# A change to a kernel

A Trainium2 kernel in raw Bass. Each change is traced through the code before it is run; then its result is given, and at the end why.

## The inputs

From the reference program:

~~~python
D_MODEL = 1024
BATCH = 1
SEQ = 1024
DEPTH = 1
MIX_WIDTH = D_MODEL
POOL_WINDOWS = (2, 4, 8, 16)
N_POOL_GROUPS = 4
POOL_WIDTH = D_MODEL // 4
POOL_GROUP = POOL_WIDTH // N_POOL_GROUPS
CONV_WIDTH = D_MODEL // 4
CONV_HEADS = 4
CONV_K = 3
HEAD_DIM = 64
N_Q_HEADS = (D_MODEL // 2) // HEAD_DIM
N_KV_HEADS = 2
GQA_GROUP = N_Q_HEADS // N_KV_HEADS
Q_WIDTH = N_Q_HEADS * HEAD_DIM
KV_WIDTH = N_KV_HEADS * HEAD_DIM
WINDOW = 128
BLOCK = 128
IN_SIZES = (POOL_WIDTH, CONV_WIDTH, CONV_WIDTH, CONV_WIDTH, Q_WIDTH, KV_WIDTH, KV_WIDTH)
IN_WIDTH = POOL_WIDTH + 3 * CONV_WIDTH + Q_WIDTH + 2 * KV_WIDTH
D_FF = 2816
EPS = 1e-6
NEG_INF = -1e30
kernel_name = "hybrid_pool_conv_swa_sink_block"
_drawn_inputs = setup_inputs
def setup_inputs(seed: int = 0) -> dict:
    key = jax.random.key(seed)
    ks = jax.random.split(key, 16)
    f32 = jnp.float32
    def nrm(k, shape, scale):
        return jax.random.normal(k, shape, f32) * scale
    def gain(k, width):
        return 1.0 + 0.1 * jax.random.normal(k, (DEPTH, width), f32)
    return {
        "x": nrm(ks[0], (BATCH, SEQ, D_MODEL), 1.0),
        "norm_mix_pre": gain(ks[1], D_MODEL),
        "w_in": nrm(ks[2], (DEPTH, D_MODEL, IN_WIDTH), D_MODEL ** -0.5),
        "pool_w": nrm(ks[3], (DEPTH, N_POOL_GROUPS, POOL_GROUP, POOL_GROUP), POOL_GROUP ** -0.5),
        "pool_scale": gain(ks[4], POOL_WIDTH),
        "conv_w": nrm(ks[5], (DEPTH, CONV_K, CONV_WIDTH), CONV_K ** -0.5),
        "attn_sinks": nrm(ks[6], (DEPTH, N_Q_HEADS), 0.5),
        "w_o": nrm(ks[7], (DEPTH, MIX_WIDTH, D_MODEL), MIX_WIDTH ** -0.5),
        "norm_mix_post": gain(ks[8], D_MODEL),
        "norm_ffn_pre": gain(ks[9], D_MODEL),
        "ffn_w_up": nrm(ks[10], (DEPTH, D_MODEL, 2 * D_FF), D_MODEL ** -0.5),
        "ffn_conv_w": nrm(ks[11], (DEPTH, CONV_K, 2 * D_FF), CONV_K ** -0.5),
        "ffn_conv_b": nrm(ks[12], (DEPTH, 2 * D_FF), 0.02),
        "ffn_w_down": nrm(ks[13], (DEPTH, D_FF, D_MODEL), D_FF ** -0.5),
        "norm_ffn_post": gain(ks[14], D_MODEL),
    }
def setup_inputs(seed=0):
    import zlib
    import numpy as np
    out = dict(_drawn_inputs(seed))
    spreads = {}
    factors = {'attn_sinks': 8.0, 'ffn_conv_b': 3.532}
    for name, (base, spread) in spreads.items():
        noise = np.random.default_rng([zlib.crc32(name.encode()), seed]).standard_normal(out[name].shape)
        drawn = base * np.exp(spread * noise) if base else spread * noise
        out[name] = __import__('jax').numpy.asarray(drawn.astype(out[name].dtype))
    for name, factor in factors.items():
        out[name] = (out[name] * factor).astype(out[name].dtype)
    return out
~~~

## The kernel

This version passes the check below. Parts that the changes do not touch are left out, as marked.

~~~python
from contextlib import ExitStack
import concourse.bass as bass
import numpy as np
from concourse import mybir
F32 = mybir.dt.float32
F32R = mybir.dt.float32r
U32 = mybir.dt.uint32
ALU = mybir.AluOpType
ACT = mybir.ActivationFunctionType
AX = mybir.AxisListType
P = 128
SEQ = 1024
DM = 1024
KD = DM // P
NT = SEQ // P
HALF = 512
# ... lines 17 to 20 left out
HD = 64
NH = 8
EPS = 1e-6
QK_SCALE = HD ** -0.5
# ... lines 25 to 33 left out
UNIT = [(b, kv) for kv in range(2) for b in range(3)]
UNIT += [(b, kv) for b in range(3, NT) for kv in range(2)]
UNITS = len(UNIT)
# ... lines 37 to 51 left out
def build(nc, consts, x, norm_mix_pre, w_in, pool_w, pool_scale, conv_w, attn_sinks, w_o,
# ... lines 53 to 68 left out
    with ctx:
        def alloc(stack, name, shape, dt=F32):
            return stack.enter_context(nc.sbuf_tensor(name, shape, dt))
        def sem(name):
            return ctx.enter_context(nc.semaphore(name))
# ... lines 74 to 90 left out
        k_hi = alloc(h1, "k_hi", [P, 2, SEQ], F32R)
        k_lo = alloc(h1, "k_lo", [P, 2, SEQ], F32R)
        mix_pc = alloc(h1, "mix_pc", [P, NT, 4, P])
        q_parts = alloc(h1, "q_parts", [P, NT, NH, P], F32R)
        h1.close()
        h1b = ExitStack()
        alloc(h1b, "under_mix_att", [P, NT * KD * P])
        mix_att = alloc(h1b, "mix_att", [P, NT, 2, 4, P])
        h1b.close()
        h2 = ExitStack()
        h2hi = alloc(h2, "h2hi", [P, NT, KD, P], F32R)
        h2lo = alloc(h2, "h2lo", [P, NT, KD, P], F32R)
        h2.close()
        h3 = ExitStack()
        ffa = alloc(h3, "ffa", [P, 4, DM])
        ffb = alloc(h3, "ffb", [P, 4, DM])
        h3.close()
        alloc(ctx, "region_h", [P, 2 * NT * KD * P])
        x1 = ExitStack()
        hhi = alloc(x1, "hhi", [P, NT, KD, P], F32R)
        hlo = alloc(x1, "hlo", [P, NT, KD, P], F32R)
        wo_hi = hhi[:].rearrange("p t k c -> p t (k c)")
        wo_lo = hlo[:].rearrange("p t k c -> p t (k c)")
        xa = ExitStack()
        xin = alloc(xa, "xin", [P, 3, DM])
        hrow_a = alloc(xa, "hrow_a", [P, 2, DM])
        gain_t = alloc(xa, "gain_t", [P, KD])
        gain_rows = alloc(xa, "gain_rows", [P, P])
# ... lines 119 to 127 stand in the diff
        pool_d = alloc(xb_, "pool_d", [P, 2, SEQ])
        v_tok = alloc(xb_, "v_tok", [P, NT, P])
        pool_mat = alloc(xb_, "pool_mat", [P, 2, P])
        neg_big = alloc(xb_, "neg_big", [P, P])
        par_rows = alloc(xb_, "par_rows", [P, 2, P])
        xb_.close()
        xb2 = ExitStack()
        alloc(xb2, "under_conv", [P, 8 * HALF])
        gate_y = alloc(xb2, "gate_y", [P, SEQ])
# ... lines 137 to 144 stand in the diff
        mhi_odd = alloc(xc, "mhi_odd", [P, KD, P], F32R)
        mlo_odd = alloc(xc, "mlo_odd", [P, KD, P], F32R)
        hrow_c = alloc(xc, "hrow_c", [P, DM])
        mhi, mlo = (mhi_even, mhi_odd), (mlo_even, mlo_odd)
        xc.close()
        x1.close()
        x2_ = ExitStack()
        r_hi = [alloc(x2_, f"r_hi{i}", [P, 4, 4, P], F32R) for i in range(4)]
        r_lo = [alloc(x2_, f"r_lo{i}", [P, 4, 4, P], F32R) for i in range(4)]
        w2hi = alloc(x2_, "w2hi", [P, 2, DM], F32R)
        w2lo = alloc(x2_, "w2lo", [P, 2, DM], F32R)
        w_sums = alloc(x2_, "w_sums", [P, 4, HALF])
        yg = alloc(x2_, "yg", [P, 2, SEQ])
        yv = alloc(x2_, "yv", [P, 2, SEQ])
        x2_.close()
        x2w = ExitStack()
        alloc(x2w, "under_w_second", [P, 3 * 4 * HALF])
        w_second = alloc(x2w, "w_second", [P, 2, DM])
        x2w.close()
        x2a = ExitStack()
        alloc(x2a, "under_r_made", [P, 4 * 4 * HALF])
        r_full = [alloc(x2a, f"r_full{i}", [P, 4, HALF]) for i in range(4)]
        x2a.close()
        x3_ = ExitStack()
        dhi = alloc(x3_, "dhi", [P, 2, DM], F32R)
        dlo = alloc(x3_, "dlo", [P, 2, DM], F32R)
        x2f = alloc(x3_, "x2f", [P, NT, DM])
        x3_.close()
# ... lines 173 to 178 left out
        ps = ctx.enter_context(nc.psum_tensor("ps", [P, 8, HALF], F32))
        def banks(b, n=2):
            return ps[:, b:b + n, :].rearrange("p b c -> p (b c)")
        ident = cst[:, 0:P]
        free_gt = cst[:, P:2 * P]
        cur_ok = cst[:, 2 * P:3 * P]
        prev_ok = cst[:, 3 * P:4 * P]
# ... lines 186 to 246 left out
        p_turned = sem("probs_transposed")
        p_masked = sem("probs_masked")
        pv_done = sem("pv_done")
        pv_out = sem("pv_copied")
# ... lines 251 to 271 left out
        summed = sem("weight_sums_made")
        u_rounded = sem("weight_entries_rounded")
        u_split = sem("weight_entries_split")
        seven_done = sem("seven_products_done")
        kept = sem("partial_products_copied")
        folded = sem("partial_products_folded")
        yg_started = sem("gate_started")
        yv_started = sem("value_started")
        silu_done = sem("silu_done")
        up_freed = sem("up_convolved")
        act_ready = sem("act_ready")
        sum_ready = sem("act_sum_ready")
        d_rounded = sem("down_steps_rounded")
        d_split = sem("down_steps_split")
        step_done = sem("down_steps_done")
        bank_done = sem("down_banks_done")
        part_copied = sem("down_products_copied")
        part_added = sem("down_products_added")
        final = sem("out_tile_ready")
        dve_step = sem("dve_step")
        block = ctx.enter_context(nc.Block())
        use_of = [n + (n > 2) for n in range(NIN)]
        taken = [(ht_split, NT), (v_ready, 1), (k_ready, 2), (vt_ready, 1), (q_ready, 2),
                 (q_ready, 3), (q_ready, 4), (pool_in, 1), (pool_in, 2), (gate_in, 1), (conv_v, 1),
                 (mix_conv, 1), (gate_in, 2), (conv_v, 2)]
        def use_banks(m):
            return 4 if m == 2 else 2 * (m % 2)
        ALL_PROJECTED = NIN + 2
        def turn_banks(i):
# ... lines 301 to 306 stand in the diff
        def added(p):
            return 32 * len(range(HK + (HK + p) % 2, p + 1, 2))
        def buffer_saved(engine, p):
            engine.wait_ge(act_saved[p % 2], saved(p))
            if p >= HK:
                engine.wait_ge(act_added[p % 2], added(p))
        def sum_saved_of(engine, p):
            if p < HK:
                engine.wait_ge(sum_saved, 48 * (p + 1))
            else:
                engine.wait_ge(sum_added, 16 * (p + 1 - HK))
        def step_place(s, lo):
            at = s % DOWN_RING
            return (((w2lo if lo else w2hi), (wlo if lo else whi), (dlo if lo else dhi))[at // 2])[:, at % 2, :]
        def step_raw(s):
            return (DOWN0 + s + 2) % RAW
        def up_slot(n):
            return n % RAW if n < UP0 + 2 else (n + 2) % RAW
        def up_landed(engine, n):
            pair = (n - UP0) // 2
            if pair == 1:
                engine.wait_ge(second_in, 32)
            else:
                engine.wait_ge(landed[up_slot(n)], 16 * (n // RAW + 1 - (pair % 2)))
        def block_of(hi, i):
            tiles, ks = ((slice(4, 8), slice(0, 4)), (slice(4, 8), slice(4, 8)),
                         (slice(0, 4), slice(4, 8)))[i]
            return hi[:, tiles, ks, :]
        def entry(q, i, lo):
# ... lines 336 to 351 left out
        def _(sp):
# ... lines 353 to 370 left out
            def load_step(s):
# ... lines 372 to 388 left out
                near, far = slice(k * P, (k + 1) * P), slice((HK + k) * P, (HK + k + 1) * P)
# ... lines 390 to 413 left out
            def save_act(p):
                sp.wait_ge(act_ready, p + 1)
                rows, j = slice(p * P, (p + 1) * P), p % 2
                if p < HK:
                    sp.dma_start(act_dram[rows, 0:HALF], yv[:, j, 0:HALF]).then_inc(act_saved[j], 16)
                    sp.dma_start(r_dram[7][rows, :], yv[:, j, HALF:]).then_inc(act_saved[j], 16)
                    sp.wait_ge(sum_ready, p + 1)
                    for i in (5, 6, 4):
                        sp.dma_start(r_dram[i][rows, :], act_sum).then_inc(sum_saved, 16)
                else:
                    sp.dma_start(act_dram[rows, :], yv[:, j, :]).then_inc(act_saved[j], 16)
# ... lines 425 to 467 left out
            sp.wait_ge(pv_done, UNITS)
# ... lines 469 to 513 left out
            for t in range(4):
                for c in range(2):
                    cols = slice(c * HALF, (c + 1) * HALF)
# ... lines 517 to 522 left out
        def _(pool):
# ... lines 524 to 526 left out
            def root(i, seen):
                pool.wait_ge(squared, seen)
                pool.tensor_scalar(meansq[:, i:i + 1], sumsq[:, i:i + 1], 1.0 / DM, EPS,
                                   ALU.mult, ALU.add).then_inc(ms_ready, 1)
# ... lines 531 to 536 left out
            for g in range(4):
                h = HD * (g % 2)
                pool.dma_start(pool_mat[h:h + HD, g // 2, h:h + HD], pool_w[0, g])\
# ... lines 540 to 576 left out
            def add_act(p):
                k, j = p - HK, p % 2
                rows = slice(k * P, (k + 1) * P)
# ... lines 580 to 582 left out
                for i in (7, 6):
                    pool.dma_start(r_dram[i][rows, :], yv[:, j, HALF:], accum_op=ALU.add)\
                        .then_inc(act_added[j], 16)
                pool.wait_ge(sum_ready, p + 1)
                pool.dma_start(r_dram[4][rows, :], act_sum, accum_op=ALU.add).then_inc(sum_added, 16)
# ... lines 588 to 611 left out
        def _(act):
            def round_weight(base, q, hi, slot):
                n = base + RAW * q
                act.wait_ge(landed[base % RAW], 16 * (base // RAW + 1 + q))
                act.activation(hi[:, slot, :], wraw[:, base % RAW, :], ACT.Copy)\
# ... lines 617 to 628 left out
            def round_h(i, hi):
# ... lines 630 to 632 left out
                if NT <= i < NT + 4:
                    act.wait_ge(w_split, W_O0 + KD)
                    act.activation(r_raw[0][:, i - NT, :], ps[:, turn_banks(i)[0], :], ACT.Copy)
                act.activation(hi[:, i % NT, :, :].rearrange("p k c -> p (k c)"),
                               banks(*turn_banks(i)), ACT.Copy).then_inc(ht_rounded, 1)
# ... lines 638 to 645 left out
            for t in range(2, NT, 2):
                round_h(t, hhi)
                round_h(t + 1, hhi)
                if t + 2 < NT:
                    square_x(t + 2)
                    square_x(t + 3)
            def take(m):
                act.wait_ge(proj_done, m + 1)
                return banks(use_banks(m))
            round_ring(2)
            src = take(0)
            for kv in range(2):
                for e in range(2):
                    last = act.activation(k_hi[e * HD:(e + 1) * HD, kv, :],
                                          src[kv * HD:(kv + 1) * HD, :], ACT.Copy)
                last.then_inc(k_rounded, 1)
            act.activation(v_chan, take(1), ACT.Copy).then_inc(v_ready, 1)
            round_ring(3)
            def round_q(j):
                src = take(use_of[2 + j])
                for e in range(2):
                    act.activation(q_parts[0:HD, :, 2 * j + e, :],
                                   src[e * HD:(e + 1) * HD, :]
                                   .rearrange("p (b c) -> p b c", b=NT), ACT.Copy)\
                       .then_inc(q_rounded, 1)
            round_q(0)
            round_ring(4)
            round_q(1)
# ... lines 674 to 696 stand in the diff
                               ACT.Copy, scale=pool_sc(i)).then_inc(pool_out, 1)
            def evacuate(s):
                if s < 0:
                    round_q(3)
                elif s < 2:
                    if s == 0:
                        act.wait_ge(pads, 3)
                    else:
                        act.wait_ge(pool_ready, 1)
                    act.activation(pool_u[:, PAD:], take(7 + s), ACT.Copy).then_inc(pool_in, 1)
                elif s % 3 == 2:
                    if s == 2:
                        act.wait_ge(pool_ready, 2)
                    if s == 5:
                        act.wait_ge(mix_conv, 1)
                    act.activation(gate_y[:, :], take(7 + s), ACT.Copy).then_inc(gate_in, 1)
            def start_conv(c):
                act.wait_ge(conv_v, c + 1)
                act.activation(gate_y[:, :], conv_in[:, :], ACT.Copy,
# ... lines 716 to 722 stand in the diff
                    round_q(2)
                if u % 2 == 0:
                    if u >= 2 and u != 8:
                        evacuate(u // 2 - 2)
                    round_ring(SLOT0 + u // 2 + 1)
                if u == 11:
                    start_conv(0)
                exps(u)
                if u in POOL_SLOT:
                    copy_pooled(POOL_SLOT.index(u))
                if u == 8:
                    evacuate(2)
            def round_wo(k):
                round_weight(W_O0 + k, 0, wo_hi, k)
            def round_entry(q, i):
                pair = PLAIN + q
                before = 4 * q + i - RING
                if before >= 0:
                    act.wait_ge(seven_done, 7 * (before // 4) + ENTRY_LAST[before % 4])
                elif (4 * q + i) % RING >= 2:
                    act.wait_ge(up_done, 2 * PLAIN)
                if i in (0, 3):
                    n = UP0 + 2 * pair + (i == 3)
                    up_landed(act, n)
                    raw = raw_blocks(pair)
                    src = raw[:, 0:2, :] if i == 0 else raw[:, 3:4, :]
                else:
                    act.wait_ge(summed, 3 * q + (1 if i == 1 else 3))
                    src = w_sums[:, 0:2, :] if i == 1 else w_sums[:, 2:4, :]
                out = entry(q, i, False)
                act.activation(out[:, 0:1, :] if i == 3 else out, src, ACT.Copy)\
                   .then_inc(u_rounded, 1)
            def round_difference(i):
                if i == 2:
                    act.wait_ge(wo_done, NT)
                    act.wait_ge(first_taken, 4)
                elif i == 0:
                    act.wait_ge(r_taken, 4)
                else:
                    act.wait_ge(r_made, 1 + i)
                act.activation(r_hi[i][:, :, :, :].rearrange("p t k c -> p (t k c)"),
                               r_raw[i].rearrange("p t c -> p (t c)"),
                               ACT.Copy).then_inc(r_rounded, 1)
            def round_mix(t):
                if t >= 2:
                    act.wait_ge(wo_done, t - 1)
                act.activation(mhi[t % 2][:, 0:4, :], mix_pc[:, t, :, :], ACT.Copy)
# ... lines 770 to 776 stand in the diff
            act.wait_ge(pv_out, 5)
            act.wait_ge(p_turned, UNITS)
            round_mix(0)
            act.wait_ge(proj_done, ALL_PROJECTED - 1)
            round_wo(0)
            round_mix(1)
# ... lines 783 to 788 stand in the diff
                round_wo(k)
            round_ring(UP0)
            round_ring(UP0 + 1)
            act.wait_ge(mix_conv, 3)
            for t in range(NT):
                src = wo_bank(t)
                act.wait_ge(wo_done, t + 1)
                if t >= 2:
                    act.wait_ge(x2_saved[t % 2], 16 * (t // 2))
                act.activation(x2b[:, t % 2, :], banks(src), ACT.Square,
                               accum_out=sumsq[:, NT + 2 * t:NT + 2 * t + 1]).then_inc(squared, 1)
                if t + 2 < NT:
                    round_mix(t + 2)
                if t >= 1:
                    round_h(NT + t - 1, h2hi)
                act.wait_ge(x2_ready, t + 1)
                act.activation(hrow_c[:, :], x2b[:, t % 2, :], ACT.Square,
                               accum_out=sumsq[:, NT + 2 * t + 1:NT + 2 * t + 2])\
                   .then_inc(squared, 1)
            round_difference(2)
            act.wait_ge(hrow_ready, 2 * NT)
            round_entry(0, 0)
            round_h(2 * NT - 1, h2hi)
            def start_plain(p, val):
                act.wait_ge(up_done, 2 * p + val + 1)
                if val == 0:
                    act.activation(yg[:, p % 2, :], banks(4 * (p % 2)), ACT.Identity,
                                   bias=ffn_bias(p), scale=ffn_tap(2, p)).then_inc(yg_started, 1)
                else:
# ... lines 818 to 823 left out
            def keep(q, which):
# ... lines 825 to 833 left out
                act.activation(out, ps[:, (v0, g1, v0)[which], :], ACT.Copy).then_inc(kept, 1)
# ... lines 835 to 847 left out
            def round_step(s):
# ... lines 849 to 862 left out
                if i == NEGATED:
                    act.activation(hi[:, 0:HALF], raw[:, 0:HALF], ACT.Copy, scale=-1.0)
                    act.activation(hi[:, HALF:], raw[:, HALF:], ACT.Copy).then_inc(d_rounded, 1)
                else:
                    act.activation(hi, raw, ACT.Copy).then_inc(d_rounded, 1)
            def copy_product(i, t):
                out = {0: ffb[:, t, 0:HALF], 1: ffa[:, t, 0:HALF], 3: ffa[:, t, HALF:]}[i]
                act.wait_ge(bank_done, 4 * i + t + 1)
                act.activation(out, ps[:, t, :], ACT.Copy).then_inc(part_copied, 1)
# ... lines 872 to 927 left out
            for t in range(4):
                act.wait_ge(bank_done, 24 + t + 1)
                square((ps[:, 4 + t, :], yg[:, 0, 0:HALF]), half_sums[:, 4 + t:4 + t + 1], 8 + t,
                       DM ** -0.5)
        @block.vector
        def _(dve):
# ... lines 934 to 946 left out
            def norm_x(t):
                dve.wait_ge(rstd_ready, t + 1)
                if t < 2:
                    dve.tensor_scalar(hrow_a[:, t, :], xin[:, t, :], rstd[:, t:t + 1], None,
                                      ALU.mult).then_inc(hrow_ready, 1)
# ... lines 952 to 954 left out
                dve.scalar_tensor_tensor(hrow_a[:, t % 2, :], xin[:, t % 3, :], rstd[:, t:t + 1],
                                         gain_a[:, :], ALU.mult, ALU.mult)\
                   .then_inc(hrow_ready, 1)
            def low_h(i, hi, lo):
# ... lines 959 to 963 left out
                if NT <= i < NT + 4:
                    t, b = i - NT, turn_banks(i)[0]
                    dve.wait_ge(w_split, UP0 + 2)
                    dve.tensor_tensor(r_raw[2][:, t, :], ps[:, b + 1, :], r_raw[0][:, t, :],
                                      ALU.subtract).then_inc(first_taken, 1)
                elif i >= NT + 4:
                    t, b = i - NT - 4, turn_banks(i)[0]
                    dve.tensor_tensor(r_raw[0][:, t, :], ps[:, b, :], r_raw[0][:, t, :],
                                      ALU.subtract).then_inc(r_taken, 1)
            def scale_turned(t):
                dve.wait_ge(turned, t + 1)
                rows = banks(*turn_banks(t)).rearrange("p (k c) -> p k c", k=KD)
                dve.tensor_tensor(rows, rows, gain_t[:, :].rearrange("p (k o) -> p k o", o=1)
                                  .broadcast_to([P, KD, P]), ALU.mult).then_inc(scaled, 1)
# ... lines 978 to 980 left out
            finish_step(dve.tensor_copy(gain_t[:, :], ps[:, 3, 0:KD]))
# ... lines 982 to 1000 left out
            for kv in range(2):
                dve.wait_ge(k_rounded, kv + 1)
                for e in range(2):
                    rows = slice(e * HD, (e + 1) * HD)
                    last = dve.tensor_tensor(k_lo[rows, kv, :], src[kv * HD:(kv + 1) * HD, :],
                                             k_hi[rows, kv, :], ALU.subtract)
                last.then_inc(k_ready, 1)
            dve.wait_ge(params_in, 16 * 6)
            dve.tensor_scalar(neg_sinks[:, :], sinks[:, :], -1.0, None, ALU.mult)\
               .then_inc(par_ok, 1)
            dve.wait_ge(par_turned, 1)
            dve.tensor_copy(par_a[:, :], ps[:, 6, 0:4 * NF + 8]).then_inc(par_ok, 1)
            dve.tensor_copy(par_b[:, :], ps[:, 7, 0:4 * NF]).then_inc(par_ok, 1)
            dve.wait_ge(par_ok, 3)
            dve.tensor_scalar(neg_bias[:, :], par_b[:, 3 * NF:4 * NF], -1.0, None, ALU.mult)\
# ... lines 1016 to 1019 left out
            def low_q(j):
                src = take(use_of[2 + j])
                for e in range(2):
                    dve.wait_ge(q_rounded, 2 * j + e + 1)
                    last = dve.tensor_tensor(q_parts[HD:P, :, 2 * j + e, :],
                                             src[e * HD:(e + 1) * HD, :]
                                             .rearrange("p (b c) -> p b c", b=NT),
                                             q_parts[0:HD, :, 2 * j + e, :], ALU.subtract)
                last.then_inc(q_ready, 1)
            low_q(0)
            low_ring(4)
            dve.tensor_copy(v_tok[:, :, :].rearrange("p b c -> p (b c)"), take(3))\
               .then_inc(vt_ready, 1)
            low_q(1)
            low_ring(5)
            sink_view = [x[:, :].rearrange("p (v g e) -> p v e g", v=2, g=2)
                         for x in (sinks, neg_sinks)]
            def quad(u, row):
                return small[:, u % 2, row, :].rearrange("p (e g) -> p e g", e=2)
            def over_keys(x):
                return x.rearrange("p (h o) -> p h o", o=1).broadcast_to([P, 4, P])
            def over_heads(x):
                return x.rearrange("p (o j) -> p o j", o=1).broadcast_to([P, 4, P])
            def mask_scores(u):
                b, kv = UNIT[u]
                s = s_sb[:, u % 2, :, :]
                dve.wait_ge(s_copied, u + 1)
                dve.copy_predicated(s, over_heads(free_gt.bitcast(U32)),
                                    score_view[:, :, 0, :] if b else over_heads(neg_big[:, :]))\
                   .then_inc(s_masked, 1)
                dve.wait_ge(s_masked, u + 1)
                finish_step(dve.reduce_max(small[:, u % 2, 0, :], s, AX.X))
                finish_step(dve.scalar_tensor_tensor(quad(u, 1), quad(u, 0), -QK_SCALE,
                                                   sink_view[1][:, kv], ALU.mult, ALU.min))
                dve.tensor_tensor(quad(u, 2), quad(u, 1), sink_view[0][:, kv], ALU.add)\
                   .then_inc(negmax, 1)
            def norm_probs(u):
                dve.wait_ge(expd, u + 1)
# ... lines 1058 to 1074 stand in the diff
                finish_step(dve.tensor_tensor(dst[rows, PAD:], src[rows, PAD:],
                                            src[rows, PAD - by:PAD + SEQ - by], ALU.add))
            def pool_sums(i):
                dve.wait_ge(pool_in, i + 1)
                if i == 0:
                    dve.wait_ge(pads, 3)
                    trailing_sum(sum_a, pool_u, 1)
                    trailing_sum(sum_b, sum_a, 2, slice(HD, P))
                else:
                    trailing_sum(sum_a, pool_u, 1)
                    trailing_sum(sum_b, sum_a, 2)
            def longer_sums():
                trailing_sum(sum_a, sum_b, 4)
                trailing_sum(sum_b, sum_a, 8, slice(HD, P))
            def pool_means(i):
                halves = ((sum_a, slice(0, HD)), (sum_b, slice(HD, P)))
                for total, rows in halves:
                    ins = dve.scalar_tensor_tensor(
                        pool_d[rows, i, PAD:], total[rows, 2 * PAD:], inv_w[rows, i:i + 1],
                        pool_u[rows, 2 * PAD:], ALU.mult, ALU.subtract)
                for total, rows in halves:
                    ins = dve.tensor_tensor(pool_d[rows, i, 0:PAD], total[rows, PAD:2 * PAD],
                                            inv_cnt[rows, i, :], ALU.mult)
                finish_step(ins)
                dve.tensor_tensor(pool_d[:, i, 0:PAD], pool_d[:, i, 0:PAD],
                                  pool_u[:, PAD:2 * PAD], ALU.subtract).then_inc(pool_ready, 1)
            def conv_step(s):
                c = (s - 2) // 3
                if s % 3 == 0:
                    dve.wait_ge(gate_in, c + 1)
                    dve.tensor_tensor(conv_in[:, :], take(7 + s), gate_y[:, :], ALU.mult)\
                       .then_inc(conv_v, 1)
                if s == 4:
                    gate_conv(0, take(7 + s), slice(0, NT))
            def gate_conv(c, src, tiles):
                as_tiles = "p (t c) -> p t c"
                dve.tensor_tensor(mix_pc[:, tiles, 2 + c, :],
                                  src.rearrange(as_tiles, t=NT)[:, tiles, :],
                                  gate_y[:, :].rearrange(as_tiles, t=NT)[:, tiles, :], ALU.mult)\
                   .then_inc(mix_conv, 1)
            def conv_taps(c):
                dve.wait_ge(conv_y, c + 1)
                for j, by in ((1, 1), (0, 2)):
                    finish_step(dve.scalar_tensor_tensor(
                        gate_y[:, by:], conv_in[:, :SEQ - by], conv_tap(j, c), gate_y[:, by:],
                        ALU.mult, ALU.add))
# ... lines 1121 to 1135 left out
            for u in range(UNITS):
# ... lines 1137 to 1169 left out
            def first_sum(i, part, hi):
                dve.scalar_tensor_tensor(quarter(r_raw[i]), quarter(part), -1.0, hi,
                                         ALU.mult, ALU.subtract).then_inc(r_made, 1)
# ... lines 1173 to 1188 left out
            mask_probs(UNITS - 1)
            conv_taps(1)
            for c in range(2):
                dve.wait_ge(proj_done, NIN + 1 + c)
                gate_conv(1, banks(0), slice(4 * c, 4 * c + 4))
# ... lines 1194 to 1202 left out
            for t in range(NT):
                rows = x2b[:, t % 2, :]
                i = NT + 2 * t
                dve.wait_ge(rstd_ready, i + 1)
                dve.scalar_tensor_tensor(rows, banks(wo_bank(t)), rstd[:, i:i + 1], gain_a[:, :],
                                         ALU.mult, ALU.mult).then_inc(wo_norm, 1)
# ... lines 1209 to 1212 left out
                dve.tensor_tensor(rows, rows, xres[:, :], ALU.add).then_inc(x2_ready, 1)
# ... lines 1214 to 1218 left out
                dve.scalar_tensor_tensor(hrow_c[:, :], rows, rstd[:, i + 1:i + 2], gain_b[:, :],
                                         ALU.mult, ALU.mult).then_inc(hrow_ready, 1)
# ... lines 1221 to 1223 left out
            def add_taps(y, src, f):
                finish_step(dve.scalar_tensor_tensor(y[:, 1:], src[:, :SEQ - 1], ffn_tap(1, f),
                                                   y[:, 1:], ALU.mult, ALU.add))
                dve.scalar_tensor_tensor(y[:, 2:], src[:, :SEQ - 2], ffn_tap(0, f), y[:, 2:],
                                         ALU.mult, ALU.add).then_inc(up_freed, 1)
            def low_step(s):
                dve.wait_ge(d_rounded, s + 1)
                hi, lo, raw = step_place(s, False), step_place(s, True), wraw[:, step_raw(s), :]
                if s // HK == NEGATED:
                    dve.scalar_tensor_tensor(lo[:, 0:HALF], raw[:, 0:HALF], -1.0, hi[:, 0:HALF],
                                             ALU.mult, ALU.subtract)
# ... lines 1235 to 1244 left out
            def gate_value(p, sign):
# ... lines 1246 to 1248 left out
                near, far = slice(0, HALF), slice(HALF, SEQ)
                if p < HK:
                    dve.scalar_tensor_tensor(y[:, near], y[:, near], sign, g[:, near],
                                             ALU.mult, ALU.mult)
                    dve.scalar_tensor_tensor(y[:, far], y[:, far], -sign, g[:, far],
                                             ALU.mult, ALU.mult).then_inc(act_ready, 1)
                else:
                    dve.scalar_tensor_tensor(y, y, sign, g, ALU.mult, ALU.mult)\
# ... lines 1257 to 1262 left out
            def fold(q, which):
# ... lines 1264 to 1268 left out
                dve.tensor_tensor(ps[:, (g0, v1, g1)[which], :], ps[:, (g0, v0, g1)[which], :], part,
# ... lines 1270 to 1318 left out
            def add_product(i, t):
                left, right = ffb[:, t, 0:HALF], ffb[:, t, HALF:]
                dve.wait_ge(bank_done, 4 * i + t + 1)
                if i == 2:
                    dve.wait_ge(part_copied, t + 1)
                    dve.tensor_tensor(right, ps[:, 4 + t, :], left, ALU.add).then_inc(part_added, 1)
                elif i == 4:
                    dve.wait_ge(part_added, 4 + 2 * t)
                    dve.scalar_tensor_tensor(right, ps[:, t, :], -1.0, right, ALU.mult, ALU.subtract)\
# ... lines 1328 to 1330 left out
                    dve.scalar_tensor_tensor(ps[:, 4 + t, :], right, -1.0, ffa[:, t, HALF:],
                                             ALU.mult, ALU.subtract).then_inc(part_added, 1)
                else:
                    dve.tensor_tensor(left, ps[:, t, :], left, ALU.add).then_inc(part_added, 1)
            def finish_tile(t):
                dve.wait_ge(rstd_ready, 3 * NT + t + 1)
                finish_step(dve.scalar_tensor_tensor(ffb[:, t, :], ffb[:, t, :],
                                                   rstd[:, 3 * NT + t:3 * NT + t + 1],
                                                   gain_a[:, :], ALU.mult, ALU.mult))
# ... lines 1340 to 1352 left out
            for t in range(4):
                dve.tensor_tensor(ffa[:, t, 0:HALF], ffa[:, t, 0:HALF], gain_a[:, 0:HALF], ALU.mult)
            dve.tensor_scalar(half_sums[:, 0:4], half_sums[:, 0:4], EPS, None, ALU.add)\
               .then_inc(halves_ready, 1)
            for t in range(4):
                i = 3 * NT + 4 + t
                dve.wait_ge(squared, 3 * NT + 8 + t + 1)
                finish_step(dve.scalar_tensor_tensor(ffa[:, t, HALF:], ps[:, 4 + t, :], -1.0,
                                                   gain_a[:, HALF:], ALU.mult, ALU.mult))
                dve.wait_ge(rstd_ready, i + 1)
                dve.wait_ge(x2_in[t], 16)
                for c in range(2):
                    cols = slice(c * HALF, (c + 1) * HALF)
                    dve.scalar_tensor_tensor(ffa[:, t, cols], ffa[:, t, cols],
                                             rstd[:, i:i + 1], x2f[:, t, cols],
                                             ALU.mult, ALU.add).then_inc(final, 1)
        @block.tensor
        def _(pe):
            def product(acc, w_hi, w_lo, x_hi, x_lo, first, last, looped=False):
                pe.matmul(acc, w_hi, x_hi, start=first, stop=False, skip_group_check=looped)
                pe.matmul(acc, w_hi, x_lo, start=False, stop=False, skip_group_check=looped)
                return pe.matmul(acc, w_lo, x_hi, start=False, stop=last,
                                 skip_group_check=looped)
            def turn(i, rows):
                pe.wait_ge(hrow_ready, i + 1)
                b, _ = turn_banks(i)
                for k in range(KD):
                    last = pe.transpose(ps[:, b + k // 4, (k % 4) * P:(k % 4 + 1) * P],
                                        rows[:, k * P:(k + 1) * P], ident)
# ... lines 1382 to 1386 left out
            def channels(acc_bank, slot, hi, lo, tiles, ks=range(KD)):
                acc = ps[:, acc_bank, :].rearrange("p (t c) -> p t c", t=4)
                acc = acc[:, tiles.start % 4:(tiles.stop - 1) % 4 + 1, :]
                for k in ks:
                    w = slice(k * P, (k + 1) * P)
                    last = product(acc, whi[:, slot, w], wlo[:, slot, w],
                                   hi[:, tiles, k, :], lo[:, tiles, k, :], k == 0, k == KD - 1)
                return last
            def channels_by_pass(acc_bank, n, tiles):
                acc = ps[:, acc_bank, 0:2 * P].rearrange("p (t c) -> p t c", t=2)
                for i, (w_lo, h_lo) in enumerate(((False, False), (True, False), (False, True))
# ... lines 1398 to 1408 left out
                    for k in range(KD):
                        w = (wlo if w_lo else whi)[:, n, k * P:(k + 1) * P]
                        h = (hlo if h_lo else hhi)[:, tiles, k, :]
                        last = pe.matmul(acc, w, h, start=i == 0 and k == 0,
                                         stop=i == 2 and k == KD - 1)
                return last
            def half_of(c):
                return slice(4 * c, 4 * c + 4)
            def project(m, n, c, ks=range(KD)):
                return channels(use_banks(m) + c, n % SPLIT, hhi, hlo, half_of(c), ks)
            def keep_clock(n):
                for _ in range(n):
                    pe.matmul(ps[:, 0, 0:2 * P], pool_mat[:, 0, :], pool_mat[:, :, :],
# ... lines 1422 to 1426 left out
            pe.transpose(ps[:, 3, 0:KD], gain_rows[0:KD, :], ident[0:KD, 0:KD])              .then_inc(gain_turned, 1)
# ... lines 1428 to 1430 left out
            for pair in range(NT // 2):
                tiles = slice(2 * pair, 2 * pair + 2)
# ... lines 1433 to 1445 left out
            pe.transpose(ps[:, 6, 0:4 * NF + 8], par_rows[0:4 * NF + 8, 0, :],
                         ident[0:4 * NF + 8, 0:4 * NF + 8])
            pe.transpose(ps[:, 7, 0:4 * NF], par_rows[0:4 * NF, 1, :],
                         ident[0:4 * NF, 0:4 * NF]).then_inc(par_turned, 1)
# ... lines 1450 to 1459 left out
            for b in range(NT):
                last = pe.transpose(ps[:, 2 + b // 4, (b % 4) * P:(b % 4 + 1) * P],
                                    v_chan[:, b * P:(b + 1) * P], ident)
            last.then_inc(proj_done, 1)
            for n in range(3, SLOT0):
                whole_tile(n)
            def score(u):
                b, kv = UNIT[u]
                if u >= 1:
                    pe.wait_ge(s_masked, u)
                if u - 1 in POOL_SLOT:
                    pe.wait_ge(pool_out, POOL_SLOT.index(u - 1) + 1)
                if u == 0:
                    pe.wait_ge(k_ready, 2)
                    pe.wait_ge(q_ready, 2)
                if u == 3:
                    pe.wait_ge(q_ready, 4)
                first = max(b - 1, 0)
                keys = slice(first * P, (b + 1) * P)
                for e in range(2):
                    for g in range(2):
                        at = g * 2 * P + (first - b + 1) * P
                        acc = ps[:, 4 + e, at:(g + 1) * 2 * P]
                        q = q_parts[:, b, 4 * kv + 2 * g + e, :]
                        pe.matmul(acc, q, k_hi[:, kv, keys], start=True, stop=False)
                        last = pe.matmul(acc, q, k_lo[:, kv, keys], start=False, stop=True)
                last.then_inc(scored, 1)
            def turn_probs(u):
                pe.wait_ge(p_norm, u + 1)
# ... lines 1489 to 1513 stand in the diff
                if i == 0:
                    pe.wait_ge(pool_w_in, 64)
                pe.wait_ge(pool_ready, i + 1)
                pe.wait_ge(s_masked, POOL_SLOT[i] + 1)
                for c in range(2):
                    last = pe.matmul(ps[:, 4 + c, :], pool_mat[:, i, :],
                                     pool_d[:, i, c * HALF:(c + 1) * HALF],
                                     start=True, stop=True)
                last.then_inc(pool_mixed, 1)
            for u in range(SLOTS):
                n, c = SLOT0 + u // 2, u % 2
                if u < UNITS:
                    score(u)
                if 2 <= u <= UNITS:
                    turn_probs(u - 1)
                if c == 0:
                    set_free(use_of[n])
                    pe.wait_ge(w_split, n + 1)
                project(use_of[n], n, c, range(0, 4))
                if u == 1:
                    turn_probs(0)
                if u in POOL_SLOT:
                    pool_product(POOL_SLOT.index(u))
# ... lines 1537 to 1544 stand in the diff
                    for c in range(2):
                        cols = slice(c * HALF, (c + 1) * HALF)
                        last = product(ps[:, wo_bank(t) + c, :], mhi[t % 2][:, k, :],
                                       mlo[t % 2][:, k, :], wo_hi[:, k, cols], wo_lo[:, k, cols],
                                       k == 0, k == KD - 1)
                return last
            def first_two_tiles():
                for k in range(KD // 2):
                    pe.wait_ge(w_split, W_O0 + k + 1)
                    for t in range(2):
                        if k == 0:
                            pe.wait_ge(mix_split, t + 1)
                            if t == 0:
                                pe.wait_ge(mix_conv, 3)
                            else:
                                pe.wait_ge(s_masked, UNITS)
                        out_channels(t, (k,))
                for t in range(2):
                    for k in range(KD // 2, KD):
                        if t == 0:
                            pe.wait_ge(w_split, W_O0 + k + 1)
                        last = out_channels(t, (k,))
                    last.then_inc(wo_done, 1)
            def out_project(t, ks):
                if ks[0] == 0:
                    pe.wait_ge(mix_split, t + 1)
                    pe.wait_ge(wo_norm, t - 1)
                last = out_channels(t, ks)
                if ks[-1] == KD - 1:
                    last.then_inc(wo_done, 1)
            def turn_x2(t):
                if t == 0:
                    pe.wait_ge(conv_v, 2)
                elif t == 1:
                    pe.wait_ge(pv_out, UNITS)
# ... lines 1580 to 1609 left out
            def seventh(q, s, i, half, hi, lo, bank, fresh):
                pe.wait_ge(u_split, 4 * q + i + 1)
                w_hi, w_lo = entry(q, i, False), entry(q, i, True)
                acc = ps[:, bank, :].rearrange("p (t c) -> p t c", t=4)
                for k in range(4):
                    w = slice(k * P, (k + 1) * P)
                    last = product(acc, w_hi[:, half, w], w_lo[:, half, w], hi[:, :, k, :],
# ... lines 1617 to 1650 left out
            for i, (_, bank, fresh) in enumerate(DOWN_PRODUCTS):
# ... lines 1652 to 1654 left out
                for ks in groups:
                    for t in range(4):
                        tok = slice(t * P, (t + 1) * P)
                        if ks[0] == 0:
                            down_free(i, t)
                        for k in ks:
# ... lines 1661 to 1664 left out
                            last = product(ps[:, bank + t, :], hi[:, tok], lo[:, tok], hi[:, HALF:],
# ... lines 1666 to 1673 left out
def shape_constants():
# ... lines 1675 to 1677 left out
    for g, w in enumerate(POOL_WINDOWS):
        rows = slice(HD * (g % 2), HD * (g % 2 + 1))
        count[rows, g // 2] = 1.0 / np.minimum(np.arange(1, PAD + 1), w)
        window[rows, g // 2] = 1.0 / w
# ... lines 1682 to 1696 left out
~~~

## The check

Each version is built for the chip and then run in the instruction-level simulator with its race detector on. The run must end, and the outputs must be finite and agree with the reference within bounds. A version can fail by a data race, a semaphore race, a deadlock, NaN or inf, wrong values, a read of memory that it has not written, or a refusal by the build. The simulator fills memory that was never written with NaN and refuses most reads of bytes that still belong to an earlier tile.

## Change 1, to the kernel above

~~~diff
--- before.py
+++ after.py
@@ -119,9 +119,8 @@
         xa.close()
         xb_ = ExitStack()
         s_sb = alloc(xb_, "s_sb", [P, 2, 4, P])
-        prob = alloc(xb_, "prob", [P, 2, 4, P])
-        pt_cur = alloc(xb_, "pt_cur", [P, 4, P])
-        pt_prev = alloc(xb_, "pt_prev", [P, 4, P])
+        pt_cur = alloc(xb_, "pt_cur", [P, 2, 4, P])
+        pt_prev = alloc(xb_, "pt_prev", [P, 2, 4, P])
         pool_u = alloc(xb_, "pool_u", [P, PAD + SEQ])
         sum_a = alloc(xb_, "sum_a", [P, PAD + SEQ])
         sum_b = alloc(xb_, "sum_b", [P, PAD + SEQ])
@@ -137,8 +136,8 @@
         conv_in = alloc(xb2, "conv_in", [P, SEQ])
         xb2.close()
         xc = ExitStack()
+        mhi_even = alloc(xc, "mhi_even", [P, KD, P], F32R)
         gain_b = alloc(xc, "gain_b", [P, DM])
-        mhi_even = alloc(xc, "mhi_even", [P, KD, P], F32R)
         xres = alloc(xc, "xres", [P, DM])
         mlo_even = alloc(xc, "mlo_even", [P, KD, P], F32R)
         x2b = alloc(xc, "x2b", [P, 2, DM])
@@ -301,6 +300,8 @@
             return (4 + 2 * (i % 2) if i < NT else 2 + 4 * (i % 2)), 2
         def wo_bank(t):
             return 4 * (t % 2)
+        def attended(u, rows=slice(0, P)):
+            return ps[rows, 7, (u % 2) * 2 * P:(u % 2 + 1) * 2 * P]
         score_view = banks(4).rearrange("p (i w j) -> p i w j", w=2, j=P)
         def saved(p):
             return 16 * sum(2 if i < HK else 1 for i in range(p % 2, p + 1, 2))
@@ -674,23 +675,23 @@
             round_ring(5)
             def copy_scores(u):
                 act.wait_ge(scored, u + 1)
+                if u >= 2:
+                    act.wait_ge(p_turned, u - 1)
                 act.activation(s_sb[:, u % 2, :, :], score_view[:, :, 1, :], ACT.Copy)\
                    .then_inc(s_copied, 1)
             def exps(u):
                 act.wait_ge(negmax, u + 1)
-                if u >= 2:
-                    act.wait_ge(p_turned, u - 1)
                 for i in range(4):
-                    act.activation(prob[:, u % 2, i, :], s_sb[:, u % 2, i, :], ACT.Exp,
+                    act.activation(s_sb[:, u % 2, i, :], s_sb[:, u % 2, i, :], ACT.Exp,
                                    bias=small[:, u % 2, 1, i:i + 1], scale=QK_SCALE,
                                    accum_out=small[:, u % 2, 3, i:i + 1])
                 act.activation(small[:, u % 2, 4, :], small[:, u % 2, 2, :], ACT.Exp)\
                    .then_inc(expd, 1)
             def copy_attended(u):
-                act.wait_ge(pv_done, u + 1)
+                act.wait_ge(pv_done, u - u % 2 + 2)
                 b, kv = UNIT[u]
                 act.activation(mix_att[:, b, kv, 0:2, :].rearrange("p k c -> p (k c)"),
-                               ps[:, 7, 0:2 * P], ACT.Copy).then_inc(pv_out, 1)
+                               attended(u), ACT.Copy).then_inc(pv_out, 1)
             def copy_pooled(i):
                 act.wait_ge(pool_mixed, i + 1)
                 act.activation(mix_pc[:, :, i, :], banks(4).rearrange("p (t c) -> p t c", t=NT),
@@ -716,7 +717,8 @@
                                scale=conv_tap(2, c)).then_inc(conv_y, 1)
             act.wait_ge(par_ok, 3)
             for u in range(UNITS):
-                if u >= 2:
+                if u % 2 and u >= 3:
+                    copy_attended(u - 3)
                     copy_attended(u - 2)
                 copy_scores(u)
                 if u == 0:
@@ -770,7 +772,6 @@
                 act.activation(mhi[t % 2][:, 4:8, :].rearrange("p (v k) c -> p v (k c)", v=2),
                                mix_att[:, t, :, 0:2, :].rearrange("p v k c -> p v (k c)"),
                                ACT.Copy).then_inc(mix_rounded, 1)
-            copy_attended(UNITS - 2)
             start_conv(1)
             act.wait_ge(mix_conv, 2)
             act.wait_ge(pool_out, 2)
@@ -783,6 +784,7 @@
             round_wo(1)
             round_wo(2)
             round_wo(3)
+            copy_attended(UNITS - 2)
             copy_attended(UNITS - 1)
             act.wait_ge(proj_done, ALL_PROJECTED)
             for k in range(4, KD):
@@ -1058,17 +1060,17 @@
                 finish_step(dve.tensor_tensor(small[:, u % 2, 5, :], small[:, u % 2, 3, :],
                                             small[:, u % 2, 4, :], ALU.add))
                 finish_step(dve.reciprocal(small[:, u % 2, 0, :], small[:, u % 2, 5, :]))
-                p = prob[:, u % 2, :, :]
+                p = s_sb[:, u % 2, :, :]
                 dve.tensor_tensor(p, p, over_keys(small[:, u % 2, 0, :]), ALU.mult)\
                    .then_inc(p_norm, 1)
             def mask_probs(u):
                 dve.wait_ge(p_turned, u + 1)
-                if u >= 1:
-                    dve.wait_ge(pv_done, u)
+                if u >= 2:
+                    dve.wait_ge(pv_done, u - 1)
                 turned_p = ps[:, 6, :].rearrange("p (h q) -> p h q", h=4)
-                last = dve.tensor_tensor(pt_cur[:, :, :], turned_p, over_heads(cur_ok), ALU.mult)
+                last = dve.tensor_tensor(pt_cur[:, u % 2, :, :], turned_p, over_heads(cur_ok), ALU.mult)
                 if UNIT[u][0]:
-                    last = dve.tensor_tensor(pt_prev[:, :, :], turned_p, over_heads(prev_ok),
+                    last = dve.tensor_tensor(pt_prev[:, u % 2, :, :], turned_p, over_heads(prev_ok),
                                              ALU.mult)
                 last.then_inc(p_masked, 1)
             def trailing_sum(dst, src, by, rows=slice(0, P)):
@@ -1489,25 +1491,25 @@
                 if u >= 1:
                     pe.wait_ge(p_masked, u)
                 for i in range(4):
-                    last = pe.transpose(ps[:, 6, i * P:(i + 1) * P], prob[:, u % 2, i, :], ident)
+                    last = pe.transpose(ps[:, 6, i * P:(i + 1) * P], s_sb[:, u % 2, i, :], ident)
                 last.then_inc(p_turned, 1)
             def attend(u):
                 b, kv = UNIT[u]
                 pe.wait_ge(p_masked, u + 1)
                 if u == 0:
                     pe.wait_ge(vt_ready, 1)
-                if u >= 1:
-                    pe.wait_ge(pv_out, u)
+                if u >= 2:
+                    pe.wait_ge(pv_out, u - u % 2)
                 cols = slice(kv * HD, (kv + 1) * HD)
                 for e in range(2):
-                    acc = ps[e * HD:(e + 1) * HD, 7, 0:2 * P]
+                    acc = attended(u, slice(e * HD, (e + 1) * HD))
                     heads = slice(2 * e, 2 * e + 2)
                     last = pe.matmul(acc, v_tok[:, b, cols],
-                                     pt_cur[:, heads, :].rearrange("p h q -> p (h q)"),
+                                     pt_cur[:, u % 2, heads, :].rearrange("p h q -> p (h q)"),
                                      start=True, stop=b == 0)
                     if b:
                         last = pe.matmul(acc, v_tok[:, b - 1, cols],
-                                         pt_prev[:, heads, :].rearrange("p h q -> p (h q)"),
+                                         pt_prev[:, u % 2, heads, :].rearrange("p h q -> p (h q)"),
                                          start=False, stop=True)
                 last.then_inc(pv_done, 1)
             def pool_product(i):
@@ -1537,8 +1539,10 @@
                 last = project(use_of[n], n, c, range(4, KD))
                 if c == 1 or n == NIN - 1:
                     last.then_inc(proj_done, 1)
-                if 1 <= u < UNITS:
+                if u % 2 == 0 and 2 <= u < UNITS:
+                    attend(u - 2)
                     attend(u - 1)
+            attend(UNITS - 2)
             attend(UNITS - 1)
             def out_channels(t, ks):
                 for k in ks:
~~~

### Trace

1. Hunks in order.
- `xb_`: `prob` is removed, and `pt_cur` and `pt_prev` gain a `u % 2` axis.
- `xc`: `mhi_even` and `gain_b` swap places.
- New `attended(u)`: bank 7, columns 0-255 for even u, 256-511 for odd u.
- `copy_scores` takes over the `p_turned` wait from `exps`, and `exps` writes `s_sb` in place.
- `copy_attended` waits by pair, and the ACT loop calls it in pairs on odd u. `copy_attended(14)` moves behind `round_wo(3)`.
- `norm_probs` works on `s_sb`; `mask_probs` waits `pv_done >= u - 1`.
- `turn_probs` reads `s_sb`; `attend` waits `pv_out >= u - u % 2`.
- The PE loop attends in pairs on even slots, with 14 and 15 after the loop.

2. Space, in fp32 words per partition. Old `xb_`: s_sb 1024, prob 1024, pt_cur 512, pt_prev 512, total 3072. New: 1024 + 1024 + 1024 = 3072. `pool_u` and everything after it stay put. In `xc` the swapped tiles are 1024 words each, so `xres` still starts at 2048 and `mlo_even` at 3072.

3. New overlays: `mhi_even` [0,1024) lies on `s_sb`, `gain_b` [1024,2048) on `pt_cur`, `xres` on `pt_prev`. Can `round_mix(0)` overwrite live probabilities? It follows `act.wait_ge(p_turned, UNITS)`. The last use of `s_sb` is the transpose of unit 15, whose `last.then_inc(p_turned, 1)` makes the count 16. The DVE writes of `s_sb` come before that through `p_norm`. Covered.

4. Can the load of `gain_b` hit `pt_cur` while `attend(15)` reads it? The load is in a left-out part. The printed `sp.wait_ge(pv_done, UNITS)` is the needed condition, and `xres`, which lay on `pt_cur` and `pt_prev` before, needs the same one. Whether the `gain_b` load follows that line cannot be seen; no printed line shows it earlier. This stays as a residual risk.

5. Later overlay: `w2hi` covers the first 2048 words of this region, so `gain_b` and `mhi_even` swap under its two halves. ACT's `round_entry(0, 0)` comes after `act.wait_ge(hrow_ready, 2 * NT)`. By then the last `gain_b` read is done, and every `wo_done` has been seen by ACT, so `mhi_even` is finished too. The bodies of `entry` and of the down-step rounding are partly left out, but they come later on the same queues.

6. `s_sb` reuse. `copy_scores(u)` overwrites slot u % 2, last read by `turn_probs(u-2)`, which brings `p_turned` to u-1. The new wait is exactly `p_turned >= u - 1`: u=2 waits for 1, u=15 for 14. Does it stall for ever? `turn_probs(0)` stands in PE slot 1, before `score(2)` in slot 2; `turn_probs(13)` stands in slot 14, before `score(15)`. No cycle.

7. In-place `exps(u)`: ACT waits `negmax >= u + 1`, raised after `finish_step(dve.reduce_max(...))` has consumed `s`. Input and output have the same address, element by element. The sums go to `small` row 3, whose reader for u-2 precedes `p_norm`, hence `p_turned` u-1, already awaited. `norm_probs` starts after `expd >= u + 1`, which the last ACTIVATE raises. The Trainium skill gives ScalarE a strict FIFO queue. `turn_probs` starts after `p_norm`. Ordered.

8. `pt_cur[u % 2]`: `mask_probs(u)` overwrites what `attend(u-2)` read. That attend makes `pv_done` u-1, the new wait. u=2 waits for 1, u=3 for 2, u=15 for 14. `pt_prev` is neither written nor read when b = 0 (units 0 and 3), since `if b:` guards the read and `if UNIT[u][0]` the write. No stale half is read: each attend uses the slot its own mask wrote, after `p_masked >= u + 1`.

9. Bank 7: can PE write one half while ACT reads the other? The Trainium skill says such an overlap in one bank and quadrant is a collision even at disjoint columns.
- Copies 0 and 1 wait `pv_done >= 2`: both writes finished.
- Attends 2 and 3 wait `pv_out >= 2`: both copies finished.
- Copies 8 and 9 wait for 10; attends 10 and 11 wait for 10.
- Copies 14 and 15 wait for 16; attends 14 and 15 wait for 14.

The phases of reading and writing never overlap.

10. Accumulation bits: `attend(1)` with `start=True` clears the bits of bank 7 in its quadrants, while columns 0-255 hold unit 0's data. The Trainium skill says bits are cleared and data kept, and unit 0's group is already closed, so nothing adds to it afterwards. Each start precedes its own group's second matmul with no other group between. Values survive.

11. Pair schedule on PE: slot 2 attends 0,1; slot 4 attends 2,3; slot 14 attends 12,13; after the loop 14,15. Every unit once. ACT: u=3 copies 0,1; u=5 copies 2,3; u=15 copies 12,13; afterwards 14,15. Every unit once, in order.

12. Deadlock, first trips. ACT at u=3 waits `pv_done >= 2`, the end of slot 2. That needs `p_masked >= 2`: `mask_probs(1)` needs `p_turned >= 2`, from slot 2, and no `pv_done`. ACT at u=2 supplies `s_copied` and `expd` without a copy wait. Slot 4's `attend(2)` needs copies 0 and 1 at the start of ACT's u=3. `turn_probs(3)` in slot 4 needs `mask_probs(2)`, hence `pv_done >= 1`, from slot 2. Middle: `mask_probs(9)` needs `pv_done >= 8`, given in slot 8, while its transpose is in slot 10. No cycle.

13. Deadlock, tail. `attend(14)` needs `pv_out >= 14`, given in ACT's u=15. `attend(15)` needs `mask_probs(15)`, which needs `pv_done >= 14`, from slot 14. ACT now runs `start_conv(1)` and waits `mix_conv >= 2` before copy 14. DVE reaches that after `mask_probs(15)`, `conv_taps(1)` and `proj_done` 15, none of which needs a copy of 14. The only later reader of the count, `turn_x2(1)`, waits `pv_out >= UNITS` before banks 6 and 7 are reused. The DVE lines just before `mask_probs(UNITS - 1)` are left out.

14. `mix_att` lies on `q_parts`: both start 8192 words into the region, and unit (b, kv) lands on heads 4kv and 4kv+1 of block b, read by its own `score(u)`. Copying later only widens that gap. `round_mix(0)` and `round_mix(1)` need units 0,3 and 1,4; `pv_out >= 5` covers them. Blocks 2 to 6 need units up to 13, copied in the loop, and block 7 needs 14 and 15; `round_mix(t)` for t >= 2 first waits `wo_done >= t - 1`, which PE raises after its own `pv_out` waits, and that covers them.

15. Shapes: `attended(u)` is 256 columns, as is the flattened pair of heads in `pt_cur[:, u % 2, heads, :]` and the output of `copy_attended`. The operands keep their memories and engines.

16. Weighing: no fault is found in the printed lines. The riskiest new access is the half-bank sharing of bank 7, closed by `pe.wait_ge(pv_out, u - u % 2)` with `act.wait_ge(pv_done, u - u % 2 + 2)`. The remaining doubt is the unseen `gain_b` load, which would be a data race if it is issued too early. The forecast is a pass.

Verdict before the run: it passes the check (chance of passing: 87 in 100).

### Result

The version passed the check. It also gave the right result on a Trainium2 chip.

## Why change 1 passed

A near version failed with a data race:

~~~text
PsumBankConflict: PSUM bank conflict (core 0): Activation READ(ps) and the earlier PE WRITE(ps) both use PSUM bank 7, partitions 0-31, and nothing orders them: the earlier instruction is PE instruction #531 and engine Activation is only synchronized with PE instructions through #529.
Prior Instruction I-4504 :  PE Matmult out=[dt.float32@ps_set+3840:[[4096, 64], [1, 256]]] in=[dt.float32@pt_prev_set+512:[[1024, 128], [1, 256]], dt.float32@v_tok_set:[[1024, 128], [1, 64]]] start_tensor_calc=False stop_tensor_calc=True tile_size=(128, 64) tile_position=(0, 0) 
[cut]
~~~

From that version to this one:

~~~diff
--- before.py
+++ after.py
@@ -689,5 +689,5 @@
                    .then_inc(expd, 1)
             def copy_attended(u):
-                act.wait_ge(pv_done, u + 1)
+                act.wait_ge(pv_done, u - u % 2 + 2)
                 b, kv = UNIT[u]
                 act.activation(mix_att[:, b, kv, 0:2, :].rearrange("p k c -> p (k c)"),
@@ -1500,5 +1500,5 @@
                     pe.wait_ge(vt_ready, 1)
                 if u >= 2:
-                    pe.wait_ge(pv_out, u - 1)
+                    pe.wait_ge(pv_out, u - u % 2)
                 cols = slice(kv * HD, (kv + 1) * HD)
                 for e in range(2):
~~~

The weakest place is PSUM bank 7. `attended(u)` gives even and odd units different halves of one bank, so PE can write one half while ACT reads the other. The deciding rule is a skill page's: two engines in the same bank and partition quadrant collide even at disjoint columns. The message applies it by bank and partitions.

Pair waits keep the phases apart. `act.wait_ge(pv_done, u - u % 2 + 2)` holds copies 0 and 1 until both attends finish. `pe.wait_ge(pv_out, u - u % 2)` holds attends 2 and 3 until both copies finish.

The near version had `act.wait_ge(pv_done, u + 1)`. An even unit's copy could start while PE wrote the odd unit. The message shows this: the write goes to offset 3840, which is 7·512 + 256, the odd half, from `pt_prev` at offset 512, the odd slot. ACT is ordered only through PE instruction #529, likely the even unit's last matmul; the write is #531.

Its other differing line, `pv_out, u - 1`, asked `attend(2)` to wait for copy 0 alone, but `score(4)` ahead of it on PE waits `s_masked >= 4`, which follows `copy_scores(3)` and so copies 0 and 1 on ACT; that line is not run by itself. Before the change, single-unit waits in both directions made the engines alternate.

The trace in hindsight. The forecast was right. Step 9 decided it: it names the half-bank collision and recounts correctly for the first, middle and last pairs. Step 4 left the `gain_b` load open because its lines are left out; the check's race detector reported nothing there, which settles that doubt for the simulator, and the chip gave the right result. Steps 12 and 13 take the order inside the DVE loop partly from left-out lines, step 5 relies on partly hidden bodies, and step 14's overlay assumes nothing hidden is allocated ahead of `k_hi` in its stack.

To carry over. When a change splits one PSUM bank into halves for two units, check that each engine's wait covers both units of the pair in both directions, since disjoint columns of a bank and quadrant still collide.
